# A change to a kernel

A Trainium2 kernel in raw Bass. Each change is traced through the code before it is run; then its result is given, and at the end why.

## The inputs

From the reference program:

~~~python
D_MODEL = 1024
BATCH = 1
SEQ = 1024
DEPTH = 1
D_MIX = D_MODEL
ATT_HEADS = 8
HEAD_DIM = 64
D_ATT = ATT_HEADS * HEAD_DIM
D_CONV = D_MIX - D_ATT
DILATED_PATTERNS = ((128, 1), (512, 4), (2048, 16))
ROPE_THETA = 500000.0
ROT_DIM = HEAD_DIM // 4
CONV_WIDTH = 31
N_MEM = 256
XATT_HEADS = 4
XATT_HEAD_DIM = D_MODEL // XATT_HEADS
D_FF = 4 * D_MODEL
D_IN = 3 * D_ATT + 2 * D_CONV
EPS = 1e-6
NEG_INF = -1e30
GRID_W = 64
N_ATT_HEADS = 8
ATT_HEAD_DIM = 64
D_ATT_2 = N_ATT_HEADS * ATT_HEAD_DIM
WIN_H_MAX = 8
WIN_W = 16
Q_BLOCK_W = 16
KV_BLOCK_W = Q_BLOCK_W + WIN_W
N_COL_BLOCKS = GRID_W // Q_BLOCK_W
D_REC = D_MODEL
N_REC_BLOCKS = 16
REC_BLOCK = D_REC // N_REC_BLOCKS
CONV_W = 4
LRU_C = 8.0
N_DIR = 2
D_FF_2 = 4 * D_MODEL
D_IN_2 = 3 * D_ATT_2 + 2 * D_REC + 2 * D_MODEL
SPLITS = [int(v) for v in np.cumsum([D_ATT_2, D_ATT_2, D_ATT_2, D_REC, D_REC, D_MODEL])]
_drawn_inputs = setup_inputs
def setup_inputs(seed=0):
    out = dict(first_inputs(seed))
    for name, value in second_inputs(seed + 1).items():
        if name != "x":
            out[name + "_2"] = value
    return out
def setup_inputs(seed=0):
    import zlib
    import numpy as np
    out = dict(_drawn_inputs(seed))
    spreads = {}
    factors = {'norm_mix_g': 4.801,
     'conv_ln_g': 3.589,
     'conv_ln_b': 3.203,
     'norm_x_g': 8.0,
     'norm_mem_g': 8.0,
     'norm_mlp_g': 7.876,
     'rpb_2': 56.895,
     'b_rg_a_2': 28.092,
     'b_rg_i_2': 8.0}
    for name, (base, spread) in spreads.items():
        noise = np.random.default_rng([zlib.crc32(name.encode()), seed]).standard_normal(out[name].shape)
        drawn = base * np.exp(spread * noise) if base else spread * noise
        out[name] = __import__('jax').numpy.asarray(drawn.astype(out[name].dtype))
    for name, factor in factors.items():
        out[name] = (out[name] * factor).astype(out[name].dtype)
    return out
~~~

## The kernel

This version passes the check below. Parts that the changes do not touch are left out, as marked.

~~~python
from contextlib import ExitStack, contextmanager
import numpy as np
import concourse.bass as bass
from concourse import mybir
F32 = mybir.dt.float32
F32R = mybir.dt.float32r
ALU = mybir.AluOpType
ACT = mybir.ActivationFunctionType
AX = mybir.AxisListType
P = 128
SEQ = 1024
D = 1024
KB = D // P
TT = SEQ // P
HALF = 512
HEADS = 8
DH = 64
# ... lines 18 to 22 left out
N_MEM = 256
# ... lines 24 to 29 left out
ROUNDS = {}
_at = 0
for _name, _n in (("glu", 4), ("qkv", 6), ("w_out", 4), ("xq", 4), ("xk", 4), ("xv", 4), ("xo", 4),
                  ("ff", 32), ("rec_in", 16), ("rec_out", 4), ("qkv2", 6), ("att_out", 4),
                  ("w_out2", 4), ("ff2", 32)):
    ROUNDS[_name] = _at
# ... lines 36 to 54 left out
        self.engine, self.sem, self.count, self.loops = engine, sem, 0, []
# ... lines 56 to 65 left out
    before = [0]
# ... lines 67 to 71 left out
    before = {t: t.count for t in per_turn}
# ... lines 73 to 81 left out
def build(nc, io):
    with ExitStack() as ctx:
# ... lines 84 to 87 left out
        def at(name, offset, shape, dtype=F32):
            return nc.alloc_sbuf_tensor_at(name, [P] + list(shape), dtype, offset=BASE + offset)
        o_a, o_b, o_h = 0, 65536, 131072
# ... lines 91 to 93 left out
        o_acc = o_rstd + KIB4
        o_t = o_acc + KIB4
        o_const = o_t + 3 * KIB4
        A_hi, A_lo = at("A_hi", o_a, [KB, SEQ], F32R), at("A_lo", o_a + 32768, [KB, SEQ], F32R)
        B_hi, B_lo = at("B_hi", o_b, [KB, SEQ], F32R), at("B_lo", o_b + 32768, [KB, SEQ], F32R)
        H = at("H", o_h, [KB, SEQ])
        raw = at("raw", o_raw, [2, KB, P])
        w_hi = at("w_hi", o_split, [2, KB, P], F32R)
        w_lo = at("w_lo", o_split + 8192, [2, KB, P], F32R)
        rstd = at("rstd", o_rstd, [SEQ])
        acc = at("acc", o_acc, [SEQ])
        T = [at(f"t{i}", o_t + i * KIB4, [SEQ]) for i in range(3)]
        par = at("par", o_const, [N_PARAMS])
        o = o_const + 4 * N_PARAMS + (-4 * N_PARAMS) % 32
        ident = at("ident", o, [P])
        ones_d = at("ones_d", o + 512, [P])
        ones_c = at("ones_c", o + 1024, [P])
        rot = at("rot", o + 1536, [P])
        small = at("small", o + 2048, [100])
        mx, nmx, rsum, rinv = (small[:, 2 * i:2 * i + 2] for i in range(4))
        eps = small[:, 8:9]
        lowest = [[small[:, 76 + 2 * i + h:77 + 2 * i + h] for i in range(3)] for h in range(2)]
        sums = [small[:, 82 + 2 * i:84 + 2 * i] for i in range(3)]
        rsums = [small[:, 88 + 2 * i:90 + 2 * i] for i in range(3)]
        ln1_gain = small[:, 64:72]
        lru_c, lru_e, lru_s = small[:, 16:32], small[:, 32:48], small[:, 48:64]
        Q, K = at("Q", o_b, [4, SEQ]), at("K", o_b + 16384, [4, SEQ])
        V, O = at("V", o_b + 32768, [TT, D_ATT]), at("O", o_b + 49152, [TT, D_ATT])
        U = at("U", o_h, [CONV_BLOCKS, SEQ])
        cosT, sinT = at("cosT", o_h + 16384, [SEQ]), at("sinT", o_h + 20480, [SEQ])
        cacc = at("cacc", o_h + 28672, [SEQ])
        MK = at("MK", o_a + 57344, [MASK_W])
        MK_FIRST = [at("MK0", o_h + 24576, [SEQ]), acc]
        P1 = [[at(f"P1_{h}{i}", (o_b + 49152 + (2 * i + h) * KIB4) if i < 2 else (o_a + 49152 + h * KIB4), [SEQ])
               for i in range(3)] for h in range(2)]
        PT1 = [[at(f"PT1_{h}{i}", o_a + 16384 + (2 * i + h) * KIB4, [TT, P]) for i in range(2)] for h in range(2)]
        XQ = at("XQ", o_a, [KB, SEQ])
        MH, ML = at("MH", o_a + 32768, [KB, N_MEM], F32R), at("ML", o_a + 40960, [KB, N_MEM], F32R)
        XKT = at("XKT", o_a + 49152, [KB, N_MEM])
        XV = at("XV", o_a + 57344, [2, D])
        MSQ = at("MSQ", o_a + 49152, [KB, N_MEM])
        macc, mstd = at("macc", o_a + 57344, [N_MEM]), at("mstd", o_a + 58368, [N_MEM])
        MT = at("MT", o_t, [KB, N_MEM])
        XP = [at(f"XP{i}", o_t + 1024 * i, [N_MEM]) for i in range(2)]
        XPT = [at(f"XPT{i}", o_a + 32768 + 8192 * i, [2, SEQ]) for i in range(2)]
        LAM = at("LAM", o_b, [4, 16])
        RU, RC = T[1], at("RU", o_h, [SEQ])
        R_ = [at(f"R{i}", o_h + KIB4 * (1 + i), [SEQ]) for i in range(2)]
# ... lines 142 to 147 stand in the diff
              for k in range(2)]
        P2 = [at(f"P2_{i}", o_h + 13312 + 2560 * i, [640]) for i in range(2)]
        PT2 = [at(f"PT2_{i}", o_h + 18432 + 2560 * i, [5, P]) for i in range(2)]
        QZ2 = [at(f"QZ2_{i}", o_h + 23552 + 512 * i, [P]) for i in range(2)]
        CM = at("CM", o_h + 24576, [GRID_W])
        RM = at("RM", o_h + 24832, [NB_ROWS, GRID_W])
        psum = ctx.enter_context(nc.psum_tensor("psum", [P, 8 * HALF], F32))
        PJ = [psum[:, 1024 * s:1024 * s + 1024] for s in range(2)]
        PX = psum[:, 2048:4096]
        names = ("params raw0 raw1 w_split hi_split memory_split products free0 free1 x_first x_in0 x_in1 x_in2 x_in3 "
                 "norm_hi norm_sq norm_lo norm_acc stats std sq2 mean2 std1 "
                 "glu_first gate turned roped v_copied conv_done conv_stored ln_copied mask_in "
                 "scores masked exped inverted probs probs_t copied_t pv o_hi attended zeroed "
                 "ln_sum ln_mean ln_centred ln_sq ln_added ln_var ln_std ln_scaled ln_act ln_hi ln_lo "
                 "x_back "
                 "mem_in m_sq m_acc m_stat m_std m_norm m_hi m_lo "
                 "x_scores x_max x_exp x_probs x_turned x_copied x_pv x_hi x_lo "
                 "u_hi u_sq u_lo spilled std_out std_in "
                 "wg0 wg1 r_conv r_scan r_gates r_sig r_z r_sq r_root r_y r_out r_hi r_lo "
                 "g_sig g_out0 g_out1 g_in0 g_in1 mixed_out0 mixed_out1 mixed_in gates_in att_sum split_hi split_lo x_back2 "
                 "b2_done v2_turned v2_copied bias_in0 bias_in1 masks2 "
                 "scores2 masked2 probs2 probs_t2 copied_t2 pv2 attended2 staged2 "
                 "o2_turned o2_hi o2_lo "
                 "fin_products fin_free fin_sq fin_acc fin_stats fin_std y_ready y_out lam_exp lam_ready b2_free act_chain dve_chain pool_chain").split()
        S = {n: sem(n) for n in names}
        raw_in = [S["raw0"], S["raw1"]]
        free = [S["free0"], S["free1"]]
        def pcol(name, i=0):
            start = i + PARAMS[name]
            return par[:, bass.ds(start, 1)] if not isinstance(start, int) else par[:, start:start + 1]
        def block_of(t, k):
            return t[:, k, :] if isinstance(k, int) else t[:, bass.ds(k, 1), :].rearrange("p a b -> p (a b)")
        def wait_job(eng, q, s):
            eng.wait_ge(S["products"], 2 * q + s + 1)
        def f32(t):
            return t.bitcast(F32)
        def half_of(h):
            return slice(HALF * h, HALF * h + HALF)
        LAST = ROUNDS["ff2"] + 8 * (FF_CHUNKS - 1) + 4
        def fin_bank(n):
            return psum[:, HALF * (n % 4):HALF * (n % 4) + HALF]
        def wait_split(eng, q, s, kind):
            if kind == "memory":
                eng.wait_ge(S["memory_split"], 2 * q + (s + 1 - 2 * ROUNDS["xk"]))
            else:
                skipped = 2 * (ROUNDS["xo"] - ROUNDS["xk"]) if kind == "late" else 0
                eng.wait_ge(S["w_split"], 2 * q + (s + 1 - skipped))
        block = ctx.enter_context(nc.Block())
        @block.sync
        def _(sp):
            sp.dma_start(par[:], io["params"]).then_inc(S["params"], 16)
            for t, n in ((ident, "ident"), (ones_d, "ones_d"), (ones_c, "ones_c"), (rot, "rot")):
                sp.dma_start(t[:], io[n]).then_inc(S["params"], 16)
            def load(j, s):
                sp.dma_start(raw[:, s].rearrange("p a b -> p (a b)"), io["weights"][j]).then_inc(raw_in[s], 16)
            def rounds(start, end, kind="late"):
                with sp.Fori(start, end) as q:
                    for s in range(2):
                        wait_split(sp, q - 1, s, kind)
                        load(2 * q + s, s)
            for i in range(4):
                if i < 2:
                    load(i, i)
                if i == 0:
                    continue
                sp.dma_start(H[:, 2 * i:2 * i + 2, :], io["x"][:, 2 * i:2 * i + 2, :]).then_inc(S[f"x_in{i}"], 16)
            rounds(1, ROUNDS["xk"] + 1, "early")
            rounds(ROUNDS["xk"] + 1, ROUNDS["xo"] + 1, "memory")
            rounds(ROUNDS["xo"] + 1, ROUNDS["rec_in"])
            def load_round(q, s):
                wait_split(sp, q - 1, s, "late")
# ... lines 219 to 225 stand in the diff
            for m in range(2):
                for s in range(2):
                    load_round(r0 + 2 * m, s)
                if m:
                    spill_gate(m - 1, 0)
                load_round(r0 + 2 * m + 1, 0)
                if m:
                    spill_gate(m - 1, 1)
                load_round(r0 + 2 * m + 1, 1)
                if m == 0:
                    sp.wait_ge(S["spilled"], 16)
                    for slot in range(2):
                        load_gates(slot, slot)
            with sp.Fori(1, 4) as i:
                for par_ in range(2):
                    m = 2 * i + par_
                    sp.wait_ge(S["r_gates"], 2 * m - 2)
                    load_gates(m, par_)
                    for s in range(2):
                        load_round(2 * m + r0, s)
                    spill_gate(m - 1, 0)
                    load_round(2 * m + (r0 + 1), 0)
                    spill_gate(m - 1, 1)
                    load_round(2 * m + (r0 + 1), 1)
            r1 = ROUNDS["rec_out"]
            for s in range(2):
                load_round(r1, s)
            spill_gate(KB - 1, 0)
            load_round(r1 + 1, 0)
            spill_gate(KB - 1, 1)
            load_round(r1 + 1, 1)
            rounds(r1 + 2, N_ROUNDS)
            for n in range(2 * KB):
                part, m = half_of(n // KB), n % KB
                sp.wait_ge(S["y_ready"], n + 1)
                sp.dma_start(io["y"][:, m, part], H[:, m, part]).then_inc(S["y_out"], 16)
            sp.wait_ge(S["y_out"], 16 * 2 * KB)
        @block.gpsimd
        def _(pool):
            chain, hi_split = Tally(pool, S["pool_chain"]), Tally(pool, S["hi_split"])
            pool.wait_ge(S["params"], 80)
            pool.memset(eps, EPS).then_inc(S["zeroed"], 1)
            def split(q, s, lo=True):
                pool.wait_ge(raw_in[s], 16 * q + 16)
                if not (isinstance(q, int) and q == 0):
                    pool.wait_ge(S["products"], 2 * q + s - 1)
                pool.tensor_tensor(small[:, 12:13], ident[:, 0:1], ident[:, 0:1], ALU.mult)
                hi = pool.tensor_scalar(w_hi[:, s], raw[:, s], 1.0, 1.0, ALU.mult, ALU.mult)
# ... lines 274 to 289 left out
            def stage_queries(stages, qt, staged, scores):
                with loop(pool, 0, 4, {chain: 0, staged: 16}) as m:
                    for t in range(TT):
                        for h in range(2):
# ... lines 294 to 299 left out
                            staged(pool.tensor_copy(stages[h][rows, :], src))
# ... lines 301 to 328 left out
        def _(pe):
            split_by = ["early"]
            def job(q, s, x, kblocks=KB, order=None, ready=None, width=SEQ, turned=False):
                wait_split(pe, q, s, split_by[0])
                if not (isinstance(q, int) and q == 0):
# ... lines 334 to 336 left out
                if turned:
                    for r in range(width // P):
                        for k in order:
                            for i, (a, b) in enumerate(((hi, w_hi), (lo, w_hi), (hi, w_lo))):
                                last = pe.matmul(PJ[s][:, P * r:P * r + P], a[:, k, P * r:P * r + P], b[:, s, k, :],
                                                 start=(k == order[0] and i == 0), stop=(k == order[-1] and i == 2))
                    last.then_inc(S["products"], 1)
                    return
                step = min(width, HALF)
                for k in order:
                    if ready and ready[1][k] is not None:
                        pe.wait_ge(ready[0], ready[1][k])
                    for i, (w, b) in enumerate(((w_hi, hi), (w_hi, lo), (w_lo, hi))):
                        for c in range(0, width, step):
                            last = pe.matmul(PJ[s][:, c:c + step], w[:, s, k, :], b[:, k, c:c + step],
                                             start=(k == 0 and i == 0), stop=(k == kblocks - 1 and i == 2))
                if order[-1] == kblocks - 1:
                    last.then_inc(S["products"], 1)
            def rounds(name, n, x0, x1=None, stats=None, **kw):
                q0 = ROUNDS[name] if isinstance(name, str) else name
# ... lines 357 to 366 left out
            def norm_stats(n):
                def run():
# ... lines 369 to 373 left out
                    for h in range(2):
                        last = pe.matmul(PX[:, HALF * h:HALF * h + HALF], ones_d[:], acc[:, HALF * h:HALF * h + HALF],
                                         start=True, stop=True)
                    last.then_inc(S["stats"], 1)
# ... lines 378 to 387 left out
            def turn(g):
                pe.wait_ge(free[g % 2], ROUNDS["qkv"] + g // 2 + 1)
                if g % 3 == 2:
# ... lines 391 to 395 left out
                    for t in range(TT):
                        last = pe.transpose(PX[:, at_col + P * t:at_col + P * t + P], T[g % 2][:, P * t:P * t + P], ident[:])
                else:
# ... lines 399 to 401 left out
                    for h in range(2):
                        last = pe.matmul(PX[:, 1024 + HALF * h:1024 + HALF * h + HALF], rot[:],
                                         T[g % 2][:, HALF * h:HALF * h + HALF], start=True, stop=True)
                last.then_inc(S["turned"], 1)
            def attention(kt, v, stages, probs_buf, pt_buf, first, tiles, sems):
                staged, scores, masked, probs, probs_t, copied_t, pv, attended = (S[n] for n in sems)
                pb = parts_before(tiles)
                def head_pair(m, more=True):
                    def score(st, m=m):
                        t, h = st // 2, st % 2
                        pe.wait_ge(staged, 16 * m + (st + 1))
# ... lines 413 to 415 left out
                        for c in range(0, w, HALF):
                            n = min(HALF, w - c)
                            keys = kt[:, bass.ds(m, 1), P * first[t] + c:P * first[t] + c + n].rearrange("p a b -> p (a b)")
                            last = pe.matmul(PJ[h][:, c:c + n], stages[h][:], keys, start=True, stop=True)
                        last.then_inc(scores, 1)
                    def turn(st):
                        t, h = st // 2, st % 2
                        pe.wait_ge(probs, 16 * m + (st + 1))
                        for part in range((tiles[t] + 3) // 4):
                            for k in range(4 * part, min(4 * part + 4, tiles[t])):
                                last = pe.transpose(PX[:, P * k:P * k + P], probs_buf[h][:, P * k:P * k + P], ident[:])
                            last.then_inc(probs_t, 1)
                    def values(st):
# ... lines 429 to 432 left out
                        for k in range(tiles[t]):
                            vals = v[:, first[t] + k, bass.ds(2 * DH * m + DH * h, DH)]
                            last = pe.matmul(PX[:, 1024 + HALF * h:1024 + HALF * h + DH], pt_buf[h][:, k, :], vals,
                                             start=(k == 0), stop=(k == tiles[t] - 1))
                        last.then_inc(pv, 1)
                    if isinstance(m, int) and m == 0:
# ... lines 439 to 455 left out
            def pair_scores(p):
# ... lines 457 to 467 left out
                for c in range(0, SEQ, HALF):
                    for h in range(2):
                        rows = slice(DH * h, DH * h + DH)
                        last = pe.matmul(to[h][:, c:c + HALF], Q[rows, m, P * t:P * t + P], K[rows, m, c:c + HALF],
                                         start=True, stop=True)
                last.then_inc(S["scores"], 1)
            def pair_turn(p, part):
# ... lines 475 to 480 left out
                for k in range(4):
                    key = P * (4 * (part % 2) + k)
                    last = pe.transpose(PX[:, HALF * (part % 2) + P * k:HALF * (part % 2) + P * k + P],
                                        P1[h][p % 3][:, key:key + P], ident[:])
                last.then_inc(S["probs_t"], 1)
            def pair_values(p, half):
# ... lines 487 to 493 left out
                for k in range(4 * half, 4 * half + 4):
                    for h in range(2):
                        last = pe.matmul(PX[DH * h:DH * h + DH, 1024 + P * t:1024 + P * t + P],
                                         V[:, k, 2 * DH * m + DH * h:2 * DH * m + DH * h + DH], PT1[h][p % 2][:, k, :],
                                         start=(k == 0), stop=(k == TT - 1))
                if half:
                    last.then_inc(S["pv"], 1)
            def ln_moment(source, to, done):
                for h in range(2):
                    last = pe.matmul(to[:, HALF * h:HALF * h + HALF], ones_c[:], source[:, HALF * h:HALF * h + HALF],
                                     start=True, stop=True)
                last.then_inc(done, 1)
# ... lines 506 to 532 left out
            def turn_output(done, lo_done):
                for m in range(4):
                    if m >= 2:
                        pe.wait_ge(lo_done, m - 1)
                    for t in range(TT):
                        last = pe.transpose(PJ[m % 2][:, P * t:P * t + P], O[:, t, P * m:P * m + P], ident[:])
                    last.then_inc(done, 1)
# ... lines 540 to 567 left out
            def x_score(i):
# ... lines 569 to 571 left out
                for k in range(2):
                    last = pe.matmul(PJ[i % 2][:, 0:N_MEM], XQ[:, 2 * h + k, P * t:P * t + P], XKT[:, 2 * h + k, :],
                                     start=(k == 0), stop=(k == 1))
                last.then_inc(S["x_scores"], 1)
            def x_turn(i):
# ... lines 577 to 579 left out
                for k in range(2):
                    last = pe.transpose(PX[:, HALF * (i % 2) + P * k:HALF * (i % 2) + P * k + P],
                                        XP[i % 2][:, P * k:P * k + P], ident[:])
                last.then_inc(S["x_turned"], 1)
            def x_values(g, f):
# ... lines 585 to 588 left out
                for k in range(2):
                    last = pe.matmul(PX[:, 1024 + HALF * f:1024 + HALF * f + HALF],
                                     XV[:, k, X_DH * h + P * f:X_DH * h + P * f + P], XPT[h % 2][:, k, c:c + HALF],
                                     start=(k == 0), stop=(k == 1))
                last.then_inc(S["x_pv"], 1)
# ... lines 594 to 618 left out
            def rec_round(m, slot, first=False):
                q = 2 * m + ROUNDS["rec_in"]
                job(q, 0, A, ready=norm_ready(3) if first else None)
                if first:
# ... lines 623 to 625 left out
                pe.wait_ge(S[f"wg{slot}"], (m // 2 + 1) * 16 if isinstance(m, int) else wg_value)
                for d in range(2):
                    if d or not first:
                        pe.wait_ge(S["r_sig"], 4 * m + 2 * d)
                    pe.matmul(PX[:, 0:DH], WG[slot][:, d, :], RU[:, 0:DH], start=True, stop=True)
                    for h in range(2):
                        for b in range(2):
                            rows = slice(DH * b, DH * b + DH)
                            last = pe.matmul(PX[:, 1024 * b + HALF * h:1024 * b + HALF * h + HALF],
                                             WG[slot][rows, d, :], RU[rows, HALF * h:HALF * h + HALF],
                                             start=True, stop=True)
                    last.then_inc(S["r_gates"], 1)
                    job(q + 1, 0, A, order=[[0, 1, 2, 3], [4, 5, 6, 7]][d])
                job(q + 1, 1, A)
            rec_round(0, 0, first=True)
# ... lines 641 to 646 left out
            with pe.Fori(0, 2) as mm:
                def turn_v(i):
# ... lines 649 to 651 left out
                    for t in range(TT):
                        last = pe.transpose(PX[:, P * t:P * t + P], T[2][:, P * t:P * t + P], ident[:])
                    last.then_inc(S["v2_turned"], 1)
# ... lines 655 to 670 left out
            for n in range(2 * KB):
# ... lines 672 to 681 left out
                for k in range(KB):
# ... lines 683 to 688 left out
                    for i, (w, x) in enumerate(((hi, A_hi), (hi, A_lo), (lo, A_hi))):
                        last = pe.matmul(fin_bank(n), w, x[:, k, half_of(h)],
                                         start=(k == 0 and i == 0), stop=(k == KB - 1 and i == 2))
                last.then_inc(S["fin_products"], 1)
# ... lines 693 to 695 left out
        def _(act):
# ... lines 697 to 705 left out
            def norm_block(n, m, gain, hi=None):
                if hi is not None:
                    scale = ln1_gain[:, bass.ds(m, 1)] if gain == "ln1_g" else pcol(gain, m)
                    tallies["norm_hi"](act.activation(block_of(hi, m), block_of(H, m), ACT.Copy, scale=scale))
                if not (isinstance(m, int) and n == 0 and m == 0):
                    act.wait_ge(S["norm_acc"], m + 8 * n)
                take_waits()
                if n == 3:
                    tallies["sq2"](act.activation(T[0][:], block_of(H, m), ACT.Square, scale=pcol("final_g", m)))
                    take_waits()
                tallies["norm_sq"](act.activation(T[2][:], block_of(H, m), ACT.Square))
            def norm_std(n):
                act.wait_ge(S["stats"], n + 1)
                tallies["std"](act.activation(rstd[:], PX[:, 0:SEQ], ACT.Sqrt, bias=eps))
            act.dma_start(H[:, 0, :], io["x"][:, 0, :]).then_inc(S["x_first"], 16)
            act.dma_start(H[:, 1, :], io["x"][:, 1, :]).then_inc(S["x_in0"], 16)
# ... lines 722 to 737 left out
            act.dma_start(cosT[:], io["cos"]).then_inc(S["mask_in"], 16)
            act.dma_start(sinT[:], io["sin"]).then_inc(S["mask_in"], 16)
            for t in range(2):
                start = SEQ - P - P * t
                act.dma_start(MK_FIRST[t][:], io["dilated_mask"][:, start:start + SEQ]).then_inc(S["mask_in"], 16)
# ... lines 743 to 747 left out
            def store_conv(tile, n):
                act.wait_ge(S["conv_done"], n)
                tallies["conv_stored"](act.activation(block_of(U, tile), cacc[:], ACT.Copy))
# ... lines 751 to 797 left out
            act.dma_start(MK[:], io["dilated_mask"]).then_inc(S["mask_in"], 16)
            copy_v(3)
            for i in range(PAIRS + 3):
# ... lines 801 to 825 left out
                if i == 31:
                    act.wait_ge(S["ln_var"], 1)
                    tallies["ln_std"](act.activation(acc[:], PJ[0], ACT.Sqrt, bias=eps))
                    act.dma_start(H[:, 4:8, :], io["x"][:, 4:8, :]).then_inc(S["x_back"], 16)
# ... lines 830 to 836 left out
            act.dma_start(H[:, 0:4, :], io["x"][:, 0:4, :]).then_inc(S["x_back"], 16)
            q0 = ROUNDS["w_out"]
            act.wait_ge(S["ln_lo"], 4)
            act.dma_start(MT[:].rearrange("p a b -> p (a b)"), io["mem"]).then_inc(S["mem_in"], 16)
# ... lines 841 to 853 left out
            with act.Fori(0, 4) as i:
                for s in range(2):
                    wait_job(act, i + ROUNDS["xk"], s)
                    act.activation(block_of(XKT, 2 * i + s), PJ[s][:, 0:N_MEM], ACT.Copy).then_inc(free[s], 1)
# ... lines 858 to 891 left out
            def mlp(name, u, n, gain, hi, layer):
                q0 = ROUNDS[name]
                norm_std(n)
                def up(c, i, s):
                    evacuated(8 * c + i + q0, s)
                    m = 2 * i + s
                    tallies["u_hi"](act.activation(block_of(u[0], m), T[s][:], ACT.Square))
# ... lines 899 to 909 left out
                    per[tallies["norm_hi"]] = 2
                with loop(act, 0, 4, per) as i:
                    for s in range(2):
                        evacuated(i + (q0 + 8 * (FF_CHUNKS - 1) + 4), s)
                        norm_block(n + 1, 2 * i + s, gain, hi)
            mlp("ff", (B_hi, B_lo), 2, "ln1_g", A_hi, 0)
            act.wait_ge(S["norm_acc"], 32)
            act.wait_ge(S["norm_lo"], 32)
            act.dma_start(io["x_spill"], H[:]).then_inc(S["spilled"], 16)
            act.wait_ge(S["mean2"], 1)
            tallies["std"](act.activation(rstd[:], T[0][:], ACT.Sqrt))
            tallies["std1"](act.activation(T[1][:], PX[:, 0:SEQ], ACT.Sqrt, bias=eps))
            act.dma_start(io["std_spill"], T[1][:]).then_inc(S["std_out"], 16)
            act.wait_ge(S["lam_ready"], 1)
            act.wait_ge(S["spilled"], 16)
            def rec_out_hi(m):
                act.wait_ge(S["r_out"], m + 1)
                tallies["r_hi"](act.activation(block_of(B_hi, m), Z_[0][:], ACT.Copy))
            def rec_gates(m):
                first = isinstance(m, int) and m == 0
                act.activation(small[:, 15:16], ident[:, 0:1], ACT.Sigmoid)
                for d in range(2):
                    if not first:
                        act.wait_ge(S["r_scan"], 2 * m + (d - 1))
                    act.wait_ge(S["r_gates"], 2 * m + (d + 1))
                    for to, name in ((R_[d], "b_rg_a"), (I_[d], "b_rg_i")):
                        for b in range(2):
                            rows = slice(DH * b, DH * b + DH)
                            at_rows = rows if name == "b_rg_a" else slice(DH - DH * b, 2 * DH - DH * b)
                            gate = act.activation(to[rows, :], PX[at_rows, 1024 * b:1024 * b + SEQ], ACT.Sigmoid,
                                                  bias=pcol(name, m + 8 * d)[at_rows, :])
                        tallies["r_sig"](gate)
                if not first:
                    rec_out_hi(m - 1)
                    act.wait_ge(S["r_lo"], m)
                for d in range(2):
                    chain(act.activation(Z_[d][:], R_[d][:], ACT.Tanh, scale=lru_c[:, bass.ds(m + 8 * d, 1)]))
                for d in range(2):
                    if d:
                        act.wait_ge(S["r_sq"], 2 * m + 1)
                    tallies["r_z"](act.activation(T[2][:], R_[d][:], ACT.Exp, scale=lru_s[:, bass.ds(m + 8 * d, 1)]))
                    tallies["r_z"](act.activation(R_[d][:], R_[d][:], ACT.Exp, scale=lru_e[:, bass.ds(m + 8 * d, 1)]))
                for d in range(2):
                    act.wait_ge(S["r_sq"], 2 * m + (d + 1))
                    tallies["r_root"](act.activation(Z_[d][:], Z_[d][:], ACT.Sqrt))
                evacuated(2 * m + ROUNDS["rec_in"], 1)
                tallies["r_y"](act.activation(acc[:], T[0][:], ACT.Gelu_apprx_tanh, bias=pcol("b_in", m + B_Y)))
            rec_gates(0)
# ... lines 958 to 963 stand in the diff
                tallies["g_sig"](act.activation(t, t, ACT.Sigmoid, bias=pcol("b_in", m + bias_block)))
            def fetch_gate(m, s):
                act.dma_start(R_[s][:], block_of(io["gate_spill"], m)).then_inc(S[f"g_in{s}"], 16)
            for s in range(2):
                act.wait_ge(S["g_out0"], 16 * KB)
                fetch_gate(s, s)
            for m in range(KB):
                s = m % 2
                act.wait_ge(S[f"g_in{s}"], 16 * (m // 2) + 16)
                gate(B_GR, R_[s][:], m)
                evacuated(ROUNDS["rec_out"] + m // 2, s)
                act.dma_start(block_of(io["mixed_spill"], m), T[1 + s][:]).then_inc(S[f"mixed_out{s}"], 16)
                if m + 2 < KB:
                    fetch_gate(m + 2, s)
            for s in range(2):
                act.wait_ge(S[f"mixed_out{s}"], 16 * 4)
            act.activation(small[:, 9:10], small[:, 8:9], ACT.Copy).then_inc(S["b2_free"], 1)
            act.wait_ge(S["r_lo"], KB)
            act.dma_start(CM[:], io["col_mask"]).then_inc(S["masks2"], 16)
            act.dma_start(RM[:].rearrange("p a b -> p (a b)"), io["row_mask"]).then_inc(S["masks2"], 16)
            def load_bias(m):
                for h in range(2):
                    dst = BE[m % 2][h][:].rearrange("p a b -> p (a b)")
                    act.dma_start(dst, io["rel_bias"][2 * m + h]).then_inc(S[f"bias_in{m % 2}"], 16)
            load_bias(0)
            with loop(act, 0, 2, {tallies["b2_done"]: 6, tallies["v2_copied"]: 2}) as mm:
                for i in range(6):
                    evacuated(3 * mm + (ROUNDS["qkv2"] + i // 2), i % 2)
                    kind, m = i % 3, 2 * mm + i // 3
                    if kind == 0:
                        tallies["b2_done"](act.activation(T[2][:], T[i % 2][:], ACT.Identity, bias=pcol("b_in", m + B_V)))
                    elif kind == 1:
                        tallies["b2_done"](act.activation(block_of(Q, m), T[i % 2][:], ACT.Identity,
                                                          bias=small[:, bass.ds(m + 72, 1)], scale=DH ** -0.5))
                    else:
                        tallies["b2_done"](act.activation(block_of(K, m), T[i % 2][:], ACT.Identity, bias=pcol("b_in", m + B_K)))
                        act.wait_ge(S["v2_turned"], 2 * mm + (i // 3 + 1))
                        dst = V[:, :, bass.ds(2 * P * mm + P * (i // 3), P)]
                        tallies["v2_copied"](act.activation(dst, PX[:, 0:SEQ].rearrange("p (t c) -> p t c", c=P), ACT.Copy))
            load_bias(1)
            act.dma_start(MIX[:], io["mixed_spill"]).then_inc(S["mixed_in"], 16)
            act.wait_ge(S["g_out1"], 16 * KB)
            act.dma_start(GA[:], io["gate_spill"][:, KB:2 * KB, :]).then_inc(S["gates_in"], 16)
            for m in range(4):
                for st in range(16):
                    soft_step(m, st, NB_TILES, 1.0, P2, PT2, ("masked2", "probs_t2", "pv2", "probs2", "copied_t2"))
                if m < 2:
                    act.wait_ge(S["masked2"], 16 * m + 16)
# ... lines 1012 to 1015 left out
            act.dma_start(H[:], io["x_spill"]).then_inc(S["x_back2"], 16)
# ... lines 1017 to 1027 left out
            def fin_root(h):
                act.wait_ge(S["fin_stats"], h + 1)
                tallies["fin_std"](act.activation(rstd[:, half_of(h)], PX[:, half_of(h)], ACT.Sqrt, bias=eps))
# ... lines 1031 to 1040 left out
        def _(dve):
# ... lines 1042 to 1046 left out
            def take(q, s, out, in1, op=ALU.mult):
                wait_job(dve, q, s)
                dve.tensor_tensor(out, PJ[s], in1, op).then_inc(free[s], 1)
            def norm_block(n, m, gain, hi=None, lo=None):
                if lo is not None:
                    scale = ln1_gain[:, bass.ds(m, 1)] if gain == "ln1_g" else pcol(gain, m)
                    dve.wait_ge(S["norm_hi"], m + (8 * n + 1))
                    tl["norm_lo"](dve.scalar_tensor_tensor(block_of(lo, m), block_of(H, m), scale,
                                                           f32(block_of(hi, m)), ALU.mult, ALU.subtract))
# ... lines 1056 to 1060 left out
            def norm_std(n):
                dve.wait_ge(S["std"], n + 1)
                chain(dve.reciprocal(rstd[:], rstd[:]))
# ... lines 1064 to 1081 left out
            tl["glu_first"](dve.tensor_tensor(T[0][:], T[0][:], rstd[:], ALU.mult))
            dve.wait_ge(free[1], ROUNDS["glu"] + 1)
            chain(dve.tensor_tensor(U[:, 0, :], U[:, 0, :], rstd[:], ALU.mult))
# ... lines 1085 to 1106 left out
            for i in range(1, 4):
                q = i + ROUNDS["glu"]
                take(q, 0, T[0][:], rstd[:])
                dve.wait_ge(S["gate"], i + 1)
                take(q, 1, T[0][:], rstd[:])
# ... lines 1112 to 1124 left out
            for g in range(11):
                take(ROUNDS["qkv"] + g // 2, g % 2, T[g % 2][:], rstd[:])
# ... lines 1127 to 1181 left out
            take(ROUNDS["qkv"] + 5, 1, T[1][:], rstd[:])
# ... lines 1183 to 1224 left out
            def residual(name_or_q, n, gain, hi, lo, between_norm=False):
                q0 = ROUNDS[name_or_q] if isinstance(name_or_q, str) else name_or_q
# ... lines 1227 to 1235 left out
                with loop(dve, 0, 4, per) as i:
                    for s in range(2):
                        if between_norm:
                            h = block_of(H, 2 * i + s)
                            chain(dve.scalar_tensor_tensor(h, h, pcol("final_g", 2 * i + s), T[1][:], ALU.mult, ALU.mult))
                        take(i + q0, s, block_of(H, 2 * i + s), block_of(H, 2 * i + s), ALU.add)
# ... lines 1242 to 1246 left out
            def xq_round(i):
                for s in range(2):
                    take(q0 + i, s, XQ[:, 2 * i + s, :], rstd[:])
# ... lines 1250 to 1264 left out
            for s in range(2):
                take(q0 + 3, s, XQ[:, 6 + s, :], rstd[:])
# ... lines 1267 to 1272 left out
                dve.wait_ge(S["x_exp"], i + 1)
                chain(dve.reciprocal(rinv[:, h:h + 1], rsum[:, h:h + 1]))
                tl["x_probs"](dve.tensor_scalar(XP[h][:], XP[h][:], rinv[:, h:h + 1], None, ALU.mult))
            def x_out(g, f):
                dve.wait_ge(S["x_hi"], 2 * g + f + 1)
                c, k = HALF * (g % 2), 2 * (g // 2) + f
                tl["x_lo"](dve.tensor_tensor(B_lo[:, k, c:c + HALF], PX[:, 1024 + HALF * f:1024 + HALF * f + HALF],
                                             f32(B_hi[:, k, c:c + HALF]), ALU.subtract))
            def x_maximum(i):
                h = i % 2
                dve.wait_ge(S["x_scores"], i + 1)
                chain(dve.tensor_reduce(mx[:, h:h + 1], PJ[h][:, 0:N_MEM], AX.X, ALU.max))
                tl["x_max"](dve.tensor_scalar(nmx[:, h:h + 1], mx[:, h:h + 1], -X_DH ** -0.5, None, ALU.mult))
            x_maximum(0)
            for i in range(X_HEADS * TT):
                if i + 1 < X_HEADS * TT:
                    x_maximum(i + 1)
                x_norm(i)
                if i > 4 and i % 4 in (2, 3):
                    x_out(i // 4 - 1, i % 4 - 2)
            for f in range(2):
                x_out(X_HEADS * TT // 4 - 1, f)
            residual("xo", 2, "mlp_g", A_hi, A_lo)
            def mlp(name, u, n, gain, hi, lo, layer):
                q0 = ROUNDS[name]
                norm_std(n)
                def up(c):
                    with loop(dve, 0, 4, {tl["u_lo"]: 2}) as i:
                        for s in range(2):
                            m = 2 * i + s
                            wait_job(dve, 8 * c + i + q0, s)
                            dve.scalar_tensor_tensor(T[s][:], PJ[s], 0.0, rstd[:], ALU.max, ALU.mult).then_inc(free[s], 1)
                            dve.wait_ge(S["u_sq"], 8 * c + m + (32 * layer + 1))
                            tl["u_lo"](dve.tensor_tensor(block_of(u[1], m), T[s][:], f32(block_of(u[0], m)), ALU.subtract))
                with loop(dve, 0, FF_CHUNKS - 1, {tl["u_lo"]: 8}) as c:
                    up(c)
                    with dve.Fori(0, 4) as i:
                        for s in range(2):
                            take(8 * c + i + (q0 + 4), s, block_of(H, 2 * i + s), block_of(H, 2 * i + s), ALU.add)
                up(FF_CHUNKS - 1)
                if layer:
                    return
                residual(q0 + 8 * (FF_CHUNKS - 1) + 4, n + 1, gain, hi, lo)
            mlp("ff", (B_hi, B_lo), 2, "ln1_g", A_hi, A_lo, 0)
            dve.wait_ge(S["stats"], 4)
            chain(dve.tensor_scalar(T[0][:], PX[:, 0:SEQ], EPS, EPS * EPS, ALU.mult, ALU.add))
            tl["mean2"](dve.tensor_tensor(T[0][:], T[0][:], PX[:, 1024:2048], ALU.add))
            norm_std(3)
# ... lines 1321 to 1328 stand in the diff
                for j in (2, 0, 1, 3):
                    w = pcol("rec_conv_w", m + KB * j)
                    a, b = max(0, 2 - j), min(SEQ, SEQ + 2 - j)
                    if j == 2:
                        chain(dve.tensor_scalar(RU[:], RC[:], w, pcol("rec_conv_b", m), ALU.mult, ALU.add))
                    else:
                        done = tl["r_conv"] if j == 3 else chain
                        done(dve.scalar_tensor_tensor(RU[:, a:b], RC[:, a + j - 2:b + j - 2], w, RU[:, a:b], ALU.mult, ALU.add))
            def rec_out_lo(m):
                dve.wait_ge(S["r_hi"], m + 1)
                tl["r_lo"](dve.tensor_tensor(block_of(B_lo, m), Z_[0][:], f32(block_of(B_hi, m)), ALU.subtract))
            def rec_block(m, first=False, last=False):
                take(2 * m + ROUNDS["rec_in"], 1, T[0][:], rstd[:])
                dve.wait_ge(S["r_sig"], 4 * m + 4)
                for d in range(2):
                    chain(dve.tensor_tensor(I_[d][:], I_[d][:], RU[:], ALU.mult))
                if not first:
                    rec_out_lo(m - 1)
# ... lines 1347 to 1371 stand in the diff
                dve.wait_ge(S["g_sig"], m + 1)
                if m >= 2:
                    dve.wait_ge(S[f"mixed_out{s}"], 16 * (m // 2))
                take(ROUNDS["rec_out"] + m // 2, s, T[1 + s][:], R_[s][:])
            dve.wait_ge(S["std_in"], 16)
            chain(dve.reciprocal(acc[:], acc[:]))
            dve.wait_ge(S["masks2"], 32)
            def bias_parts(m, h):
                be, bi = BE[m % 2][h], BI[m % 2][h]
                columns = CM[:].rearrange("p (a b) -> p a b", a=1).to_broadcast([P, 16, GRID_W])
                return (lambda: chain(dve.tensor_tensor(be[:], be[:], columns, ALU.add)),
                        lambda: chain(dve.tensor_tensor(bi[:], be[:, 3:3 + NB_ROWS, :], RM[:], ALU.add)))
            dve.wait_ge(S["b2_free"], 1)
            with dve.Fori(0, 2) as mm:
                for i in range(6):
                    if i >= 2:
                        dve.wait_ge(S["b2_done"], 6 * mm + (i - 1))
                    take(3 * mm + (ROUNDS["qkv2"] + i // 2), i % 2, T[i % 2][:], rstd[:])
                dve.wait_ge(S["b2_done"], 6 * mm + 6)
            dve.wait_ge(S["bias_in0"], 32)
            for h in range(2):
                for part in bias_parts(0, h):
                    part()
            for m in range(4):
                def nb_mask(t, h, m=m):
                    if NB_TILES[t] == 5:
                        return BI[m % 2][h][:].rearrange("p a b -> p (a b)")
                    d0 = 2 * NB_FIRST[t] - 2 * t + 7
                    return BE[m % 2][h][:, d0:d0 + 8, :].rearrange("p a b -> p (a b)")
                def between(st, m=m):
                    if m < 3 and st in (4, 6, 8, 10):
                        i = st // 2 - 2
                        dve.wait_ge(S[f"bias_in{(m + 1) % 2}"], 32 * ((m + 1) // 2) + 32)
                        bias_parts(m + 1, i % 2)[i // 2]()
                soft_steps(m, NB_FIRST, NB_TILES, 1.0, P2, nb_mask,
                           ("scores2", "probs_t2", "pv2", "masked2", "attended2"), between)
            for m in range(4):
                dve.wait_ge(S["o2_hi"], m + 1)
                tl["o2_lo"](dve.tensor_tensor(B_lo[:, m, :], PJ[m % 2], f32(B_hi[:, m, :]), ALU.subtract))
            def split_low(m):
                dve.wait_ge(S["split_hi"], m + 1)
                tl["split_lo"](dve.tensor_tensor(A_lo[:, m, :], T[1 + m % 2][:], f32(A_hi[:, m, :]), ALU.subtract))
            dve.wait_ge(S["mixed_in"], 16)
            for m in range(KB):
                q, s = ROUNDS["att_out"] + m // 2, m % 2
                dve.wait_ge(S["g_sig"], KB + m + 1)
                take(q, s, T[0][:], GA[:, m, :])
                dve.wait_ge(free[s], q + 1)
                tl["att_sum"](dve.tensor_tensor(T[1 + s][:], T[0][:], MIX[:, m, :], ALU.add))
                if m:
                    split_low(m - 1)
            split_low(KB - 1)
# ... lines 1424 to 1427 left out
            def fin_inverse(h):
                dve.wait_ge(S["fin_std"], h + 1)
                chain(dve.reciprocal(rstd[:, half_of(h)], rstd[:, half_of(h)]))
            def fin_scale(h, m):
                part = H[:, m, half_of(h)]
                tl["y_ready"](dve.scalar_tensor_tensor(part, part, pcol("lnf_g", m), rstd[:, half_of(h)], ALU.mult, ALU.mult))
# ... lines 1434 to 1523 left out
def kernel(**inputs):
# ... lines 1525 to 1528 left out
    io = {n: nc.dram_tensor(n, a.shape, F32, kind="ExternalInput").ap() for n, a in arrays.items()}
    io["y"] = nc.dram_tensor("y", (P, KB, SEQ), F32, kind="ExternalOutput").ap()
    for n in ("x_spill", "mixed_spill"):
        io[n] = nc.dram_tensor(n, (P, KB, SEQ), F32, kind="Internal").ap()
    io["gate_spill"] = nc.dram_tensor("gate_spill", (P, 2 * KB, SEQ), F32, kind="Internal").ap()
    io["std_spill"] = nc.dram_tensor("std_spill", (P, SEQ), F32, kind="Internal").ap()
    build(nc, io)
# ... lines 1536 to 1538 left out
~~~

## The check

Each version is built for the chip and then run in the instruction-level simulator with its race detector on. The run must end, and the outputs must be finite and agree with the reference within bounds. A version can fail by a data race, a semaphore race, a deadlock, NaN or inf, wrong values, a read of memory that it has not written, or a refusal by the build. The simulator fills memory that was never written with NaN and refuses most reads of bytes that still belong to an earlier tile.

## Change 1, to the kernel above

~~~diff
--- before.py
+++ after.py
@@ -142,6 +142,7 @@
         I_ = [at(f"I{i}", o_h + KIB4 * (3 + i), [SEQ]) for i in range(2)]
         Z_ = [at(f"Z{i}", o_h + KIB4 * (5 + i), [SEQ]) for i in range(2)]
         WG = [at(f"WG{i}", o_h + KIB4 * 7 + 2048 * i, [2, P]) for i in range(2)]
+        GS = [at("GS0", o_b + 28672, [SEQ]), at("GS1", o_b + 61440, [SEQ])]
         MIX, GA = at("MIX", o_a, [KB, SEQ]), at("GA", o_a + 32768, [KB, SEQ])
         BE = [[at(f"BE{k}{i}", (o_t if k else o_h) + KIB4 * i, [16, GRID_W]) for i in range(2)] for k in range(2)]
         BI = [[at(f"BI{k}{i}", o_h + (27392 if k else 8192) + 2560 * i, [NB_ROWS, GRID_W]) for i in range(2)]
@@ -219,7 +220,8 @@
                 load(2 * q + s, s)
             def spill_gate(m, s):
                 sp.wait_ge(free[s], 2 * m + (r0 + 2))
-                sp.dma_start(block_of(io["gate_spill"], m + KB * s), RC[:]).then_inc(S[f"g_out{s}"], 16)
+                staged = (RC, RU)[s] if isinstance(m, int) and m == KB - 1 else GS[s]
+                sp.dma_start(block_of(io["gate_spill"], m + KB * s), staged[:]).then_inc(S[f"g_out{s}"], 16)
             def load_gates(m, slot):
                 sp.dma_start(WG[slot][:].rearrange("p a b -> p (a b)"), io["w_gates"][m]).then_inc(S[f"wg{slot}"], 16)
             r0 = ROUNDS["rec_in"]
@@ -958,6 +960,7 @@
             with loop(act, 1, KB, {tallies["r_y"]: 1, tallies["r_sig"]: 4, tallies["r_z"]: 4,
                                    tallies["r_root"]: 2, tallies["r_hi"]: 1, chain: 2}) as m:
                 rec_gates(m)
+            act.wait_ge(S["g_out0"], 16 * (KB - 1))
             rec_out_hi(KB - 1)
             act.dma_start(acc[:], io["std_spill"]).then_inc(S["std_in"], 16)
             def gate(bias_block, t, m):
@@ -1321,8 +1324,6 @@
             dve.wait_ge(S["std_out"], 16)
             def rec_conv(m):
                 q = 2 * m + ROUNDS["rec_in"]
-                if not (isinstance(m, int) and m == 0):
-                    dve.wait_ge(S["g_out1"], 16 * m)
                 take(q, 0, RC[:], rstd[:])
                 dve.wait_ge(free[0], q + 1)
                 chain(dve.tensor_scalar(RC[:], RC[:], pcol("b_in", m + B_U), None, ALU.add))
@@ -1347,25 +1348,29 @@
                 for d in range(2):
                     dve.wait_ge(S["r_z"], 4 * m + (2 * d + 1))
                     tl["r_sq"](dve.scalar_tensor_tensor(Z_[d][:], T[2][:], 1.0, Z_[d][:], ALU.add, ALU.mult))
-                take(2 * m + (ROUNDS["rec_in"] + 1), 0, RC[:], rstd[:])
+                def take_gate(s):
+                    if not (first or last):
+                        dve.wait_ge(S[f"g_out{s}"], 16 * m)
+                    take(2 * m + (ROUNDS["rec_in"] + 1), s, ((RC, RU) if last else GS)[s][:], rstd[:])
+                take_gate(0)
                 for d in range(2):
                     dve.wait_ge(S["r_root"], 2 * m + (d + 1))
                     chain(dve.tensor_tensor(I_[d][:], I_[d][:], Z_[d][:], ALU.mult))
                     way = slice(None, None, -1 if d else 1)
                     tl["r_scan"](dve.tensor_tensor_scan(Z_[d][:, way], R_[d][:, way], I_[d][:, way], 0.0, ALU.mult, ALU.add))
+                take_gate(1)
+                if not last:
+                    rec_conv(m + 1)
                 chain(dve.tensor_tensor(Z_[0][:], Z_[0][:], Z_[1][:], ALU.add))
                 dve.wait_ge(S["r_y"], m + 1)
                 tl["r_out"](dve.tensor_tensor(Z_[0][:], Z_[0][:], acc[:], ALU.mult))
-                dve.wait_ge(S["g_out0"], 16 * m + 16)
-                take(2 * m + (ROUNDS["rec_in"] + 1), 1, RC[:], rstd[:])
-                if not last:
-                    rec_conv(m + 1)
             rec_conv(0)
             rec_block(0, first=True)
             rec_per = {chain: 2 + 3 + 4, tl["r_conv"]: 1, tl["r_sq"]: 2, tl["r_scan"]: 2, tl["r_out"]: 1, tl["r_lo"]: 1}
             with loop(dve, 1, KB - 1, rec_per) as m:
                 rec_block(m)
             rec_block(KB - 1, last=True)
+            dve.wait_ge(S["g_out1"], 16 * (KB - 1))
             rec_out_lo(KB - 1)
             for m in range(KB):
                 s = m % 2
~~~

### Trace

1. Hunks in order.
   - `GS` is added: GS0 at o_b+28672, GS1 at o_b+61440, 4096 bytes each.
   - `spill_gate` reads `GS[s]` for m below 7. For m = 7 it reads RC (s=0) or RU (s=1).
   - Act gains `wait_ge(S["g_out0"], 112)` before `rec_out_hi(7)`.
   - `rec_conv` loses its `g_out1` wait of 16*m.
   - `rec_block` gets `take_gate(0)` and `take_gate(1)` with waits of 16*m for middle trips only. `take_gate(1)` and `rec_conv(m+1)` move ahead of the Z sum, and the `g_out0` 16*m+16 wait goes.
   - DVE gains `wait_ge(S["g_out1"], 112)` before `rec_out_lo(7)`.

2. Which live bytes does GS cover? B_hi is [8, 1024] F32R at o_b, so block 7 is o_b+28672 to 32768, exactly GS0. B_lo block 7 starts at 32768+28672 = 61440, exactly GS1. LAM takes 256 bytes at o_b, clear of both. Earlier readers are the last ff matmuls. The first GS0 write is in `rec_block(0)` after `wait_job(dve, q, s)` for job (r0+1, 0), a later job on PE, whose matmuls complete in program order. The earlier reads are over by then.

3. GS reuse. At m=0 there is no earlier spill. At m=1, `take_gate(0)` waits g_out0 >= 16, so spill 0 has landed. At m=4 it waits 64, which is four spills (0 to 3). At m=6 it waits 96. `take_gate(1)` does the same on g_out1. Each spill waits free[s] >= 2m+r0+2, and job q = 2m+r0+1 raises free[s] to q+1, the same number. Each semaphore has one spill in flight at a time, since the next take waits for the full count. GS write and spill alternate correctly.

4. Block 7 written for real. `rec_out_hi(7)` follows g_out0 >= 112, spills 0 to 6 of GS0. `rec_out_lo(7)` follows g_out1 >= 112. Spill 7 uses RC and RU, not GS. Could the count 112 be met early by an eighth spill's partial increments? The eighth GS-side spill on the same semaphore is issued when free[s] reaches 2*7+r0+2, while the seventh may still be unfinished, because the last take has no g_out wait. By the Trainium skill's DMA page, two in-flight DMAs on one semaphore can fill each other's count. Here seven spills plus part of the eighth could in principle read 112. The removed `g_out1` wait used to separate these. That is a possible semaphore weakness. The printed passing code already assumes some order within the SP queue (step 9), so it is noted and not ranked first.

5. Middle trips: RC and RU. RC is now only the conv input, written by `take(q, 0, RC[:], rstd[:])` and read on DVE alone for m up to 6, so losing the g_out1 wait costs nothing there. RU is rewritten by `rec_conv(m+1)`. Its PE readers are the gate matmuls of m, all issued before `job(q + 1, 1, A)`, and `take_gate(1)` waits for that job. DVE's own reads `I_[d] * RU` precede through `chain`. RU holds.

6. Deadlock? At m, DVE waits g_out0 >= 16m from `spill_gate(m - 1, 0)`. SP reaches it after loading round 2m+r0, which needs splits of round 2m+r0-1 and r_gates 2m-2, all from trip m-1. `spill_gate(m - 1, 1)` needs the split of (2m+r0, 0), which needs products up to job (2m+r0-1, 0). Nothing there needs DVE's trip m. PE in round m+1 runs both first jobs and then waits for conv, and `rec_conv(m+1)` waits only for the first. No cycle appears. The per-trip counts in `rec_per` stay the same because no tallied call is added or lost.

7. The last trip. `take_gate(0)` writes RC and `take_gate(1)` writes RU, and `RU, RC = T[1], at("RU", o_h, [SEQ])`, so RU is T[1]. SP then issues: loads of round r1 (s=0, 1), `spill_gate(KB - 1, 0)`, `load_round(r1 + 1, 0)`, `spill_gate(KB - 1, 1)`, `load_round(r1 + 1, 1)`. The second spill is a DMA reading T[1], and it brings g_out1 to 128. Who writes T[1] next? The DVE mixing loop: at m=0, s=0, `take(ROUNDS["rec_out"] + m // 2, s, T[1 + s][:], R_[s][:])` writes T[1].

8. Which line orders that write after the DMA read? Among the waits before it are:
   - DVE's `g_out1` >= 112, seven spills and not the eighth;
   - `g_sig` >= 1, which comes from Act after `g_in0` >= 16. `fetch_gate` is behind `act.wait_ge(S["g_out0"], 16 * KB)`, the other semaphore, and spill (7,0) precedes spill (7,1) in the queue;
   - the `mixed_out` wait, skipped for m < 2;
   - products for job (r1, 0), whose weights were loaded before both final spills.

   None implies g_out1 = 128. Even if transfers on SP's queue are credited with finishing in order, a later DMA on that queue would have to be waited for. The first is `load_round(r1 + 1, 1)`, needed only by job (r1+1, 1), taken at m=3. The only wait for g_out1 >= 128 is Act's, before the GA load, far later.

9. Before the change the final s=1 spill read RC at o_h, which the mixing loop never writes. Its next writer is `load_bias(0)` into BE[0][0], behind `mixed_out1` >= 64 and hence behind the load of (r1+1, 1). So queue order could cover the old form, but it cannot cover T[1] at m=0. RC itself at m=7 keeps that later successor.

10. Other places. GS operands are F32 in SBUF written by DVE from PSUM and F32 SBUF, legal. The last RU write follows PE's and DVE's reads of RU as in step 5. Moving the Z sum behind `rec_conv(m+1)` is harmless, since Z_ and acc are not touched by the conv, and Act's `rec_out_hi(m)` still waits r_out.

11. Weighing. The T[1] write at m=0 against the spill DMA's read of RU has no ordering edge on any schedule, so it ranks above the partial-count concern of step 4. In time the spill may well finish first, so values may come out right, but the check runs a race detector. The forecast is a data race on T[1] between SP's last gate spill and DVE's first mixing take.

Verdict before the run: it fails with a data race (chance of passing: 10 in 100).

### Result

The version failed with a data race.

~~~text
RaceCondition: Single-core race (core 0)
WRITE(t1_60) without proper synchronization with prior op READ(t1_60) that updates g_out1 to 128, but this WRITE only waited on g_out1 >= 112. The prior op is SDMA packets on HWDGE queue of SP (qSPDynamicHW) engines 0,1,2,3,4,5,6,7,8,9,10,11,12,13,14,15 (#190 on engine 0).
Prior Instruction I-432 :  SP DMACopy wait:S[free1]>=78 out=[dt.float32@gate_spill_set+15360:[[16384, 128], [1, 1024]]] in=[dt.float32@t1_60_set:[[1024, 128], [1, 1024]]] queue=qSPDynamicHW mode=Copy oob_is_err=True cce_op=AluOpType.bypass single_packet=False ant_dge_precooked=True  update:S[g_out1]+=16
Current Instruction I-15704 : DVE TensorTensor wait:S[products]>=157 out=[dt.float32@t1_60_set:[[1024, 128], [1, 1024]]] in=[dt.float32@psum_set:[[4096, 128], [1, 1024]], dt.float32@R0_103_set:[[1024, 128], [1, 1024]]] op=AluOpType.mult  update:S[free0]++1
~~~

## Trying a fix

Steps 7 to 9 found this fault: `t1_60` is T[1], alias RU. I-432 is `spill_gate(KB - 1, 1)` and raises `g_out1` to 128; I-15704 is the m=0 mixing take, which waited only for 112. DVE needs the full count; the partial-count weakness of step 4, also present on Act's `g_out0` wait, needs it too.

~~~diff
--- before.py
+++ after.py
@@ -961,5 +961,5 @@
                                    tallies["r_root"]: 2, tallies["r_hi"]: 1, chain: 2}) as m:
                 rec_gates(m)
-            act.wait_ge(S["g_out0"], 16 * (KB - 1))
+            act.wait_ge(S["g_out0"], 16 * KB)
             rec_out_hi(KB - 1)
             act.dma_start(acc[:], io["std_spill"]).then_inc(S["std_in"], 16)
@@ -1371,5 +1371,5 @@
                 rec_block(m)
             rec_block(KB - 1, last=True)
-            dve.wait_ge(S["g_out1"], 16 * (KB - 1))
+            dve.wait_ge(S["g_out1"], 16 * KB)
             rec_out_lo(KB - 1)
             for m in range(KB):
~~~

The count 128 includes the last spill, so T[1] is free before the mixing take, and no eighth spill can fill a wait for seven. The new risk is deadlock. The last spills need the final gate takes and weight splits up to (r1, 0), whose products wait reaches only job (r1-1, 0); neither needs `rec_out_hi(7)` or `rec_out_lo(7)`. Left-out lines likely add no such dependence, so a pass is favoured. Chance of passing: 86 in 100.

The patched version passed the check.

The run confirms that 128 on `g_out1` removes the race on T[1] without a deadlock; the patched version was not run on a chip. It cures that fault but over-orders: `rec_out_lo(7)` and `rec_out_hi(7)` now wait for spills of RU and RC, which they do not touch. Act's hunk was not tested alone. "needs it too" is likely false for step 4's doubt: spill (6, s) likely lands before spill (7, s) is issued. The forecast guessed at left-out lines.

## Why change 1 failed

The deciding rule is the Trainium skill's on DMA: of its semaphore's values, only the full increment of that DMA says it is done, so a wait that stops one spill short says nothing of the last one's read. Before the change that spill read RC, which the mixing loop does not write. A chip is exposed too: DVE could overwrite T[1] under the read and put mixed values in `gate_spill`.

The trace in hindsight. The forecast before the first run was right. Step 8 decided it, with step 7 naming the alias.

Step 3 is false in the reason it gives, "since the next take waits for the full count": the last take has no such wait. Step 6 is false in "all from trip m-1": `r_gates` 2m-2 is reached by trip m-2. Its "runs both first jobs" rests on left-out lines.

Step 4's doubt likely closes even with waits of 112: spill (7, s) waits for job (77, s), whose weights follow spill (6, s) on SP's queue. With all 16 engines used, the ordered increments of those loads land after that spill's writes. The patched version waits for all eight spills on both semaphores, so the doubt does not arise there.

To carry over. When a staging buffer for an outgoing DMA is moved onto an alias of another buffer, find the next writer under every name of those bytes and check that something orders it after that very DMA's read, the last one included, such as a wait that counts that DMA.
